# A change to a kernel

A Trainium2 kernel in raw Bass. Each change is traced through the code before it is run; then its result is given, and at the end why.

## The inputs

From the reference program:

~~~python
D_MODEL = 1024
BATCH = 1
SEQ = 1024
DEPTH = 1
CHUNK = 64
ATTN_HEAD_DIM = 64
ATTN_HEADS = (D_MODEL // 2) // ATTN_HEAD_DIM
ATTN_WIDTH = ATTN_HEADS * ATTN_HEAD_DIM
LEFT_CHUNKS = 8
BAND_CHUNKS = LEFT_CHUNKS + 1
REL_CLIP = 128
DN_HEAD_DIM = 128
DN_HEADS = (D_MODEL - ATTN_WIDTH) // DN_HEAD_DIM
DN_WIDTH = DN_HEADS * DN_HEAD_DIM
CONV_K = 4
FFN_HIDDEN = -(-8 * D_MODEL // (3 * 256)) * 256
IN_COLS = 3 * ATTN_WIDTH + 4 * DN_WIDTH + 2 * DN_HEADS
EPS = 1e-6
kernel_name = 'hymba_chunked_attn_gated_deltanet_block'
_drawn_inputs = setup_inputs
def setup_inputs(seed: int = 0) -> dict:
    key = jax.random.key(seed)
    ks = jax.random.split(key, 17)
    f32 = jnp.float32
    def nrm(k, shape, scale):
        return jax.random.normal(k, shape, f32) * scale
    def gain(k, n):
        return 1.0 + 0.01 * jax.random.normal(k, (DEPTH, n), f32)
    x = jax.random.normal(ks[0], (BATCH, SEQ, D_MODEL), f32)
    dt = jnp.exp(jax.random.uniform(ks[9], (DEPTH, DN_HEADS), f32, math.log(1e-3), math.log(1e-1)))
    return {
        'x': x,
        'norm_mix_g': gain(ks[1], D_MODEL),
        'w_in': nrm(ks[2], (DEPTH, D_MODEL, IN_COLS), D_MODEL ** -0.5),
        'attn_q_norm_g': gain(ks[3], ATTN_HEAD_DIM),
        'attn_k_norm_g': gain(ks[4], ATTN_HEAD_DIM),
        'rel_bias': nrm(ks[5], (DEPTH, 2 * REL_CLIP + 1, ATTN_HEADS), 0.1),
        'attn_out_norm_g': gain(ks[6], ATTN_WIDTH),
        'conv_w': nrm(ks[7], (DEPTH, CONV_K, 3 * DN_WIDTH), CONV_K ** -0.5),
        'a_log': jnp.log(jax.random.uniform(ks[8], (DEPTH, DN_HEADS), f32, 1.0, 16.0)),
        'dt_bias': dt + jnp.log(-jnp.expm1(-dt)),
        'dn_out_norm_g': gain(ks[10], DN_HEAD_DIM),
        'w_out': nrm(ks[11], (DEPTH, D_MODEL, D_MODEL), D_MODEL ** -0.5),
        'norm_ffn_g': gain(ks[12], D_MODEL),
        'w_gate': nrm(ks[13], (DEPTH, D_MODEL, FFN_HIDDEN), D_MODEL ** -0.5),
        'w_up': nrm(ks[14], (DEPTH, D_MODEL, FFN_HIDDEN), D_MODEL ** -0.5),
        'w_down': nrm(ks[15], (DEPTH, FFN_HIDDEN, D_MODEL), FFN_HIDDEN ** -0.5),
    }
def setup_inputs(seed=0):
    import zlib
    import numpy as np
    out = dict(_drawn_inputs(seed))
    spreads = {}
    factors = {'norm_mix_g': 4.31,
     'attn_q_norm_g': 7.999,
     'attn_k_norm_g': 8.0,
     'attn_out_norm_g': 64.0,
     'dn_out_norm_g': 31.357,
     'norm_ffn_g': 34.616,
     'rel_bias': 8.0}
    for name, (base, spread) in spreads.items():
        noise = np.random.default_rng([zlib.crc32(name.encode()), seed]).standard_normal(out[name].shape)
        drawn = base * np.exp(spread * noise) if base else spread * noise
        out[name] = __import__('jax').numpy.asarray(drawn.astype(out[name].dtype))
    for name, factor in factors.items():
        out[name] = (out[name] * factor).astype(out[name].dtype)
    return out
~~~

## The kernel

This version passes the check below. Parts that the changes do not touch are left out, as marked.

~~~python
from contextlib import ExitStack
import numpy as np
import concourse.bass as bass
from concourse import mybir
F32 = mybir.dt.float32
F32R = mybir.dt.float32r
ACT = mybir.ActivationFunctionType
ALU = mybir.AluOpType
ds = bass.ds
P = 128
T = 1024
D = 1024
NT = T // P
KT = D // P
HALF = 512
CHUNK = 64
DHA = 64
NHA = 8
NPAIR = NHA // 2
BAND = 5
KEYS = BAND * P
CLIP = 128
TILE_ORDER = (0, 7, 1, 6, 2, 5, 3, 4)
NHD = 4
CONV = 4
FFN = 2816
NF = FFN // P
EPS = 1e-6
NEG = -1e30
LEVELS = 7
DOUBLINGS = LEVELS - 1
Q0, K0, V0, DQ0, DK0, DV0, Z0, NPROJ = 0, 4, 8, 12, 16, 20, 24, 28
U_GATES, U_TILE = 0, 1
U_OUT = U_TILE + NPROJ
U_FFN = U_OUT + KT
N_UNITS = U_FFN + 3 * NF
# ... lines 37 to 40 left out
def down_unit(f):
    return U_FFN + 3 * f + 4 if not isinstance(f, int) or f < NF - 1 else N_UNITS - 1
def gate_unit(f):
    return U_FFN + 3 * f - 1 if not isinstance(f, int) or f > 0 else U_FFN
def up_unit(f):
    return U_FFN + 3 * f if not isinstance(f, int) or f > 0 else U_FFN + 1
def ge(eng, sem, value):
    if isinstance(value, int) and value <= 0:
        return
    eng.wait_ge(sem, value)
def at(t, per=1, plus=0):
    i, off = t
    return off * per + plus if i is None else i * (2 * per) + (off * per + plus)
def wait_apart(eng, sem, value, passed):
    if isinstance(value, int):
        ge(eng, sem, value)
    else:
        eng.wait_ge(sem, value)
        eng.sem_inc(passed, 1)
def hymba_block(nc, x, units, gain_mix, gain_q, gain_k, bias_rev, gain_att, conv_w, a_log, dt_bias,
                gain_dn, gain_ffn, bias_ext, bias_rows, out):
    with ExitStack() as ctx:
        def sb(name, shape, dt=F32, stack=ctx):
            return stack.enter_context(nc.sbuf_tensor(name, shape, dt))
        def sem(name):
            return ctx.enter_context(nc.semaphore(name))
# ... lines 67 to 71 left out
        level_mask = sb("level_mask", [P, LEVELS, P])
# ... lines 73 to 92 left out
        EXL = sb("EXL", [P, 2, NHD])
        RAW = sb("RAW", [P, 2, D])
        SPLIT = sb("SPLIT", [P, 2, 2, D], F32R)
        def overlapped(*layouts):
            got = []
            for layout in layouts:
                with ExitStack() as stack:
                    got.append([sb(n, s, d, stack) for n, s, d in layout])
            return got
# ... lines 102 to 109 left out
        with ExitStack() as stack:
            HT = sb("HT", [P, 2, KT, T], F32R, stack)
# ... lines 112 to 115 left out
        ctx.enter_context(nc.sbuf_tensor("region1", [P, 2 * KT * T], F32))
        _, QB, KA, VB, BIAS, SX, PT = att
        DG, DB, KS, EX, DD, BR, PP, WT, VNEW, OSQ, ORS, STATE, NL, KB, VBD, IN, QD, KD, UT, TT = dna
        WO = outs[0]
        HS, GG = ffn1
# ... lines 121 to 126 left out
        PROJ = proj_l[0]
        LO, X2, HI, gain_ffn_bc, FXN, FJUNK = late_l
        MIX = mix_l[0]
        SQS = sq_l[1]
        ctx.enter_context(nc.sbuf_tensor("region2", [P, NPROJ * T], F32))
        XIN = PROJ[:, 20:28, :]
        gain_mix_bc = PROJ[:, 19, :]
        XN = PROJ[:, 17:19, :]
        JUNK = PROJ[:, 16, :]
        EXT = PROJ[:, 15, :]
        ones, ones_pair = PROJ[:, 14, 0:P], PROJ[:, 14, P:2 * P]
        gtmp = PROJ[:, 14, 2 * P:2 * P + NT * NHD].rearrange("p (m h) -> p m h", h=NHD)
        SQ, RS, GT, VT = (PROJ[:, j, :] for j in (26, 27, 24, 25))
        ASQ, ARS = PROJ[:, V0:V0 + 2, :], PROJ[:, V0 + 2, :]
        ps = ctx.enter_context(nc.psum_tensor("ps", [P, 8, HALF], F32))
# ... lines 142 to 158 left out
        def bank_pair(slot, base=0):
            b = base + 2 * slot
            return ps[:, b:b + 2, :]
        def unit_dma(sp, j, slot):
            sp.dma_start(RAW[:, slot, :], units[j, :, :] if isinstance(j, int)
                         else units[ds(j, 1), :, :].rearrange("u p n -> (u p) n")).then_inc(raw_in[slot], 16)
        def unit_split(pool, slot, turn, used, j, dst=None):
            dst = SPLIT[:, slot, :, :] if dst is None else dst
            pool.wait_ge(raw_in[slot], 16 * turn)
            wait_apart(pool, unit_used, used, passed_pool)
            pool.tensor_copy(dst[:, 0, :], RAW[:, slot, :]).then_inc(hi_done, 1)
            pool.wait_ge(hi_done, j)
            pool.tensor_tensor(dst[:, 1, :], RAW[:, slot, :], dst[:, 0, :].bitcast(F32),
                               ALU.subtract).then_inc(split_done, 1)
        def norm_stats(act, w, src, junk, m):
            act.activation(junk, src, ACT.Square, accum_out=ssq[:, m:m + 1]).then_inc(nrm[w]["ssq"], 1)
            act.wait_ge(nrm[w]["ssq"], m + 1)
            act.activation(ssq[:, m:m + 1], ssq[:, m:m + 1], ACT.Sqrt, bias=eps_col[:, :],
                           scale=1.0 / D).then_inc(nrm[w]["root"], 1)
        def norm_hi(act, w, m, parts, base):
            act.wait_ge(nrm[w]["turned"], m + 1)
            act.activation(parts[0][:, :, m * P:(m + 1) * P],
                           bank_pair(m % 2, base).rearrange("p b (k c) -> p (b k) c", c=P),
                           ACT.Copy).then_inc(nrm[w]["hi"], 1)
        def norm_scale(dve, w, src, gain_bc, xn, m):
            dve.wait_ge(nrm[w]["root"], m + 1)
            dve.reciprocal(rstd[:, m:m + 1], ssq[:, m:m + 1]).then_inc(nrm[w]["rstd"], 1)
            dve.wait_ge(nrm[w]["rstd"], m + 1)
            ge(dve, nrm[w]["turned"], m - 1)
            dve.scalar_tensor_tensor(out=xn[:, m % 2, :], in0=src, scalar=rstd[:, m:m + 1],
                                     in1=gain_bc, op0=ALU.mult, op1=ALU.mult).then_inc(nrm[w]["xn"], 1)
        def norm_lo(dve, w, m, parts, base):
            dve.wait_ge(nrm[w]["hi"], m + 1)
            cols = slice(m * P, (m + 1) * P)
            dve.tensor_tensor(parts[1][:, :, cols], bank_pair(m % 2, base).rearrange("p b (k c) -> p (b k) c", c=P),
                              parts[0][:, :, cols].bitcast(F32), ALU.subtract).then_inc(nrm[w]["lo"], 1)
        def norm_turn(pe, w, xn, m, base):
            pe.wait_ge(nrm[w]["xn"], m + 1)
            ge(pe, nrm[w]["lo"], m - 1)
            for k in range(KT):
                mm = pe.transpose(ps[:, base + 2 * (m % 2) + k // 4, (k % 4) * P:(k % 4 + 1) * P],
                                  xn[:, m % 2, k * P:(k + 1) * P], ident[:, :])
            mm.then_inc(nrm[w]["turned"], 1)
        def columns_unit(pe, slot, bank, right, first=0, end=T):
            width = min(HALF, end - first)
            for k in range(KT):
                for part in range(2):
                    w = SPLIT[:, slot, part, k * P:(k + 1) * P]
                    for a in range(first, end, width):
                        for other in range(2 - part):
                            mm = pe.matmul(ps[:, bank + a // HALF, a % HALF:a % HALF + width], w,
                                           right[other][:, k, a:a + width],
                                           start=(k == 0 and part == 0 and other == 0),
                                           stop=(k == KT - 1 and part == 1))
            return mm
        def row_products(pe, bank, left, unit, first=True, last=True):
            for part in range(2):
                for dh in range(2):
                    for other in range(2 - part):
                        mm = pe.matmul(ps[:, bank + dh, :], left(part), unit[:, other, dh * HALF:(dh + 1) * HALF],
                                       start=(first and part == 0 and other == 0), stop=(last and part == 1))
            return mm
        def add_rows(dve, t, bank):
            row = X2[:, t, :].rearrange("p (b c) -> p b c", c=HALF)
            dve.tensor_tensor(row, ps[:, bank:bank + 2, :], row, ALU.add).then_inc(rows_added, 1)
        J = {n: sem("side_" + n) for n in ("sq", "split", "mm", "free", "rs", "normed", "q", "v", "q_gain", "ones")}
        A = {n: sem("att_" + n) for n in
             ("gt", "gt_turned", "masked", "scores", "biased", "prob", "turned", "pt", "pv", "inv", "scaled", "ao",
              "sq", "sums", "ln", "rs", "mix")}
        G = {n: sem("gate_" + n) for n in ("in", "act", "dve", "cum")}
        S = {n: sem("dn_" + n) for n in
# ... lines 230 to 232 left out
        C = [{n: sem(f"dn_half{c}_{n}") for n in ("p_mm", "p", "t_mm", "t", "u_mm", "u")} for c in range(2)]
        mix_hi, mix_lo = sem("mix_hi"), sem("mix_lo")
        F = {n: sem("ffn_" + n) for n in ("silu", "h", "hi", "lo")}
        NU = 2 * NT
        def unit_of(w):
            qb, s = TILE_ORDER[w // 2], w % 2
            nt = min(qb + 1, BAND)
            return qb, s, nt, qb + 1 - nt
        def heads(bank):
            return ps[:, bank, :].rearrange("p (h c) -> p h c", c=P)
        def half_heads(bank):
            return ps[:, bank, 0:2 * P].rearrange("p (h c) -> p h c", c=P)
        def over_heads(tile, n=NHD):
            return tile.unsqueeze(1).to_broadcast([P, n, P])
        def over_cols(col):
            return col.unsqueeze(2).to_broadcast([P, NHD, P])
        def tile_cols(t, m):
            return t[:, ds(m, 1), :].rearrange("p a h -> p (a h)")
        def flat(t):
            return t.rearrange("p h c -> p (h c)")
        def proj_tile(j):
            return PROJ[:, ds(j, 1), :].rearrange("p a c -> p (a c)")
        def proj_banks(j):
            return PROJ[:, ds(j, 1), :].rearrange("p a (b c) -> p (a b) c", c=HALF)
        def out_bank(t):
            return 2 * t if t < 4 else 2 * (t % 2)
        def down_bank(t):
            return (4, 6, 0)[t % 3]
        HTP = (HT[:, 0, :, :], HT[:, 1, :, :])
        FFN_NORM_ACT = [("stats", 0), ("stats", 1), ("stats", 2), ("stats", 3), ("hi", 0), ("hi", 1), ("stats", 4),
                        ("hi", 2), ("hi", 3), ("stats", 5), ("hi", 4), ("hi", 5), ("stats", 6), ("stats", 7),
                        ("hi", 6), ("hi", 7)]
        FFN_NORM_DVE = [("add", 0), ("add", 1), ("add", 2), ("add", 3), ("scale", 0), ("scale", 1), ("add", 4),
# ... lines 266 to 268 left out
        FFN_NORM_PE = {4: (0, 1), 5: (2, 3), 6: (4, 5), 7: (6,)}
        def slot_of(t):
            return (t[1] + U_TILE) % 2
        def tokens(t):
            return ds(at(t) * P, P)
        with nc.Block() as block:
# ... lines 275 to 311 left out
            def dn_pool(pool, t):
                p, m = t[1] % 2, at(t)
                ge(pool, S["rows"], m + FREE0)
                for diag, parts in ((DG, gparts), (DB, bparts)):
                    for part in range(2):
                        pool.tensor_tensor(diag[:, part, :, :], over_heads(ident[:, :]),
                                           over_cols(tile_cols(parts[:, part, :, :].bitcast(F32), m)),
                                           ALU.mult).then_inc(S["diag"], 1)
                wait_apart(pool, S["turned"], m + FREE0, passed_pool)
                pool.tensor_copy(KS[:, :, :], PROJ[:, DK0:DK0 + NHD, tokens(t)]).then_inc(S["ks"], 1)
                pool.wait_ge(A["ao"], NPAIR * NT + AO0)
                pool.wait_ge(S["sub"], at(t, 1, 1))
                pool.tensor_tensor(DD[:, :, :], DD[:, :, :], over_heads(causal[:, :]), ALU.add).then_inc(S["pre"], 1)
                pool.wait_ge(S["br"], at(t, 1, 1))
                pool.wait_ge(S["dec"], at(t, 1, 1))
                pool.tensor_tensor(BR[:, :, :], DD[:, :, :], BR[:, :, :], ALU.mult).then_inc(S["db"], 1)
                wait_apart(pool, S["new_mm"], at(t, 1, 1), passed_pool)
                pool.tensor_tensor(VBD[:, p, :, :], PROJ[:, DV0:DV0 + NHD, tokens(t)],
                                   over_cols(tile_cols(beta, m)), ALU.mult).then_inc(S["vb"], 1)
                pool.wait_ge(S["nl"], at(t, 1, 1))
                pool.tensor_tensor(UT[:, p, :, :], NL[:, p, :, :], over_heads(level_mask[:, 0, :]),
                                   ALU.mult).then_inc(S["u_masked"], 1)
                pool.wait_ge(S["u_masked"], at(t, 1, 1))
                pool.tensor_tensor(UT[:, p, :, :], UT[:, p, :, :], over_heads(ident[:, :]),
# ... lines 336 to 338 left out
                pool.tensor_tensor(QD[:, p, :, :], PROJ[:, DQ0:DQ0 + NHD, tokens(t)], EX[:, :, :],
                                   ALU.mult).then_inc(S["qd"], 1)
            @block.gpsimd
            def _(pool):
# ... lines 343 to 346 left out
                pool.memset(causal[:, :], 0.0).then_inc(const_step, 1)
                pool.memset(level_mask[:, :, :], 1.0).then_inc(const_step, 1)
                pool.memset(eps_col[:, :], EPS).then_inc(const_step, 1)
                pool.wait_ge(const_step, 7)
# ... lines 351 to 365 left out
                for lv in range(LEVELS):
# ... lines 367 to 377 left out
                    pool.wait_ge(const_step, n + 2)
                    pool.memset(blocks[:, :, 0 if lv == 0 else 1, :], 0.0).then_inc(const_step if lv < LEVELS - 1 else consts, 1)
                    n += 3
                first_late = U_OUT + 1
# ... lines 382 to 412 left out
            def side_scale(act, t, n, width):
                act.wait_ge(J["mm"], at(t, 1, 1))
                ge(act, J["normed"], at(n, 1, FREE0))
                act.activation(RS.rearrange("p (b c) -> p b c", c=HALF), bank_pair(0), ACT.Ln,
                               bias=eps_col[:, :], scale=1.0 / width).then_inc(J["free"], 1)
                act.wait_ge(J["free"], at(t, 1, 1 + FREE0))
                act.activation(RS, RS, ACT.Exp, scale=-0.5).then_inc(J["rs"], 1)
            def side_square(act, t, n, done, count):
                wait_apart(act, done, count, passed_act)
                wait_apart(act, J["split"], at(n, 2, FREE0), passed_act)
                act.activation(SQ, proj_tile(at(t)), ACT.Square).then_inc(J["sq"], 1)
            def plain_tile(act, t):
                wait_apart(act, unit_used, at(t, 1, U_TILE + 1), passed_act)
                act.activation(proj_banks(at(t)), bank_pair(slot_of(t), 4), ACT.Copy).then_inc(banks_free, 1)
            def conv_tile(act, t, dst, before=None):
                wait_apart(act, unit_used, at(t, 1, U_TILE + 1), passed_act)
                act.activation(proj_banks(at(t)), bank_pair(slot_of(t), 4), ACT.Copy,
                               scale=taps[:, ds(at(t, 1, -DQ0), 1), CONV - 1]).then_inc(conv_first, 1)
                if before is not None:
                    before()
                wait_apart(act, banks_free, at(t, 1, U_TILE + 1 + BANKS0), passed_act)
                act.activation(dst, proj_tile(at(t)), ACT.Silu).then_inc(proj_final, 1)
            def conv_square(act, t):
                side_square(act, t, back(t, 4), proj_final, at(t, 1, 1 - DQ0))
            def back(t, by):
                return (t[0], t[1] - by)
            def att_pt(dve, i, u):
                nt = unit_of(u % NU)[2]
                c = i * (2 * NU)
                dve.wait_ge(A["turned"], c + (u + 1))
                if u >= 2:
                    dve.wait_ge(A["pv"], c + (u - 1))
                dve.tensor_copy(PT[:, u % 2, 0:nt * P], ps[:, 4:6, :].rearrange("p b c -> p (b c)")[:, 0:nt * P]
                                ).then_inc(A["pt"], 1)
            def dn_act_rows(act, t):
                act.wait_ge(S["rows"], at(t, 1, 1 + FREE0))
                ge(act, S["qd"], at(t))
                ge(act, S["exl"], at(t))
                act.activation(EX[:, :, :], heads(4), ACT.Exp).then_inc(S["ex"], 1)
                ge(act, S["nl"], at(t))
                act.activation(BR[:, :, :], heads(5), ACT.Copy).then_inc(S["br"], 1)
                act.wait_ge(S["pre"], at(t, 1, 1))
                act.activation(DD[:, :, :], DD[:, :, :], ACT.Exp).then_inc(S["dec"], 1)
            def dn_act_kd(act, t):
                act.wait_ge(S["ex"], at(t, 1, 1))
                ge(act, S["st"], at(t, 4))
                act.activation(EXL[:, t[1] % 2, :], EX[:, :, P - 1:P].rearrange("p h a -> p (h a)"),
                               ACT.Copy).then_inc(S["exl"], 1)
                act.wait_ge(S["turned"], at(t, 1, 1 + FREE0))
                ge(act, S["kb"], at(t, 1, 1))
                act.wait_ge(S["kv_mm"], at(t, 1, 1))
                for h in range(NHD):
                    act.activation(KD[:, t[1] % 2, h, :], ps[:, 4, h * P:(h + 1) * P], ACT.Copy,
                                   scale=DD[:, h, P - 1:P]).then_inc(S["kd"], 1)
            def dn_act_t(act, t):
                act.wait_ge(S["u_turned"], at(t, 1, 1))
                act.activation(TT[:, t[1] % 2, :, :], heads(5), ACT.Copy).then_inc(S["t_first"], 1)
            def dn_act_wt(act, t):
                ge(act, S["new_mm"], at(t, 1, USED0))
                for c in range(2):
                    act.wait_ge(S["wt_mm"], at(t, 2, c + 1))
                    act.activation(WT[:, 2 * c:2 * c + 2, :], half_heads(2 * c + 1), ACT.Copy).then_inc(S["wt"], 1)
            def dn_act_new(act, t):
                act.wait_ge(S["new_mm"], at(t, 1, 1 + USED0))
                ge(act, S["kv_mm"], at(t, 1, USED0))
                act.activation(VNEW[:, :, :], heads(6), ACT.Copy).then_inc(S["new"], 1)
            def dn_act_out(act, t):
                act.wait_ge(S["out_mm"], at(t, 1, 1 + USED0))
                ge(act, S["osum"], at(t, 1, FREE0))
                act.activation(OSQ[:, :, :], heads(7), ACT.Square).then_inc(S["osq"], 1)
                act.wait_ge(S["osum"], at(t, 1, 1 + FREE0))
                ge(act, S["mixed"], at(t, 1, FREE0))
                act.activation(ORS[:, :, :], heads(6), ACT.Ln, bias=eps_col[:, :],
                               scale=1.0 / P).then_inc(S["oln"], 1)
                act.wait_ge(S["oln"], at(t, 1, 1 + FREE0))
                act.activation(ORS[:, :, :], ORS[:, :, :], ACT.Exp, scale=-0.5).then_inc(S["ors"], 1)
            def dn_act(act, t, before, after):
                if after:
                    dn_act_rows(act, (t[0], t[1] + 1))
                if before:
                    dn_act_new(act, back(t, 1))
                    dn_act_out(act, back(t, 1))
                if after:
                    dn_act_kd(act, (t[0], t[1] + 1))
                    dn_act_t(act, (t[0], t[1] + 1))
                dn_act_wt(act, t)
            def ffn_act(act, f, par):
                act.wait_ge(unit_used, gate_unit(f) + 1)
                act.activation(GG[:, par, :].rearrange("p (b c) -> p b c", c=HALF), bank_pair(0),
                               ACT.Silu).then_inc(F["silu"], 1)
                act.wait_ge(F["h"], f + 1)
                if not isinstance(f, int) or f >= 2:
                    act.wait_ge(unit_used, down_unit(f - 2) + 1)
                act.activation(HS[:, par, 0, :], GG[:, par, :], ACT.Copy).then_inc(F["hi"], 1)
# ... lines 507 to 536 left out
                def qk_tile(t):
                    plain_tile(act, t)
                    side_scale(act, back(t, 1), back(t, 1), DHA)
                    side_square(act, t, t, banks_free, at(t, 1, U_TILE + 1 + BANKS0))
# ... lines 541 to 553 left out
                def dn_qk_tile(t):
                    conv_tile(act, t, proj_tile(at(t)), lambda: side_scale(act, back(t, 1), back(t, 5), 1))
                    conv_square(act, t)
# ... lines 557 to 600 left out
                def att_square(j):
                    ge(act, A["sums"], j - 1)
                    act.activation(ASQ[:, j % 2, :], PROJ[:, j, :], ACT.Square).then_inc(A["sq"], 1)
# ... lines 604 to 646 left out
            def side_split(dve, t, n):
                dve.wait_ge(J["sq"], at(n, 1, 1))
                ge(dve, J["mm"], at(t))
                dve.tensor_copy(SQS[:, 0, :], SQ).then_inc(J["split"], 1)
                dve.wait_ge(J["split"], at(n, 2, 1 + FREE0))
                dve.tensor_tensor(SQS[:, 1, :], SQ, SQS[:, 0, :].bitcast(F32), ALU.subtract).then_inc(J["split"], 1)
            def side_norm(dve, t, n, scalar):
                dve.wait_ge(J["rs"], at(n, 1, 1))
                dve.scalar_tensor_tensor(out=proj_tile(at(t)), in0=proj_tile(at(t)), scalar=scalar, in1=RS,
                                         op0=ALU.mult, op1=ALU.mult).then_inc(J["normed"], 1)
            def side_back(dve, j):
                dve.wait_ge(J["mm"], j + 1)
                dve.tensor_copy(PROJ[:, j, :].rearrange("p (b c) -> p b c", c=HALF), bank_pair(0)
                                ).then_inc(J["free"], 1)
            def conv_taps(dve, t):
                dve.wait_ge(conv_first, at(t, 1, 1 - DQ0))
                for d in range(1, CONV):
                    y = PROJ[:, ds(at(t), 1), d:T].rearrange("p a c -> p (a c)")
                    if d > 1:
                        dve.wait_ge(conv_tap, at(t, 2, d - 1 - 2 * DQ0))
                    dve.scalar_tensor_tensor(
                        out=y, in0=bank_pair(slot_of(t), 4).rearrange("p b c -> p (b c)")[:, 0:T - d],
                        scalar=taps[:, ds(at(t, 1, -DQ0), 1), CONV - 1 - d], in1=y,
                        op0=ALU.mult, op1=ALU.add).then_inc(conv_tap if d < CONV - 1 else banks_free, 1)
            def dn_dve_sub(dve, t):
                dve.wait_ge(S["ex"], at(t, 1, 1))
                ge(dve, S["kd"], at(t, 4))
                ge(dve, S["in"], at(t))
                dve.tensor_tensor(DD[:, :, :], heads(4), over_cols(tile_cols(gcum, at(t))),
                                  ALU.subtract).then_inc(S["sub"], 1)
            def dn_dve_gram(dve, t):
                p = t[1] % 2
                dve.wait_ge(S["gram"], at(t, 1, 1))
                dve.wait_ge(S["dec"], at(t, 1, 1))
                dve.wait_ge(S["out_mm"], at(t, 1, 1))
                dve.tensor_tensor(IN[:, p, :, :], heads(5), DD[:, :, :], ALU.mult).then_inc(S["in"], 1)
                dve.wait_ge(S["db"], at(t, 1, 1))
                dve.scalar_tensor_tensor(out=NL[:, p, :, :], in0=heads(4), scalar=-1.0, in1=BR[:, :, :],
                                         op0=ALU.mult, op1=ALU.mult).then_inc(S["nl"], 1)
            def dn_dve_kb(dve, t):
                dve.wait_ge(S["turned"], at(t, 1, 1 + FREE0))
                dve.tensor_tensor(KB[:, t[1] % 2, :, :], heads(4), over_cols(tile_cols(nbeg, at(t))),
                                  ALU.mult).then_inc(S["kb"], 1)
            def dn_dve_st(dve, t):
                dve.wait_ge(S["kv_mm"], at(t, 1, 1 + USED0))
                dve.wait_ge(S["exl"], at(t, 1, 1))
                dve.wait_ge(S["st"], at(t, 4, 4))
                for h in range(NHD):
                    dve.scalar_tensor_tensor(out=STATE[:, h, :], in0=STATE[:, h, :],
                                             scalar=EXL[:, t[1] % 2, h:h + 1], in1=ps[:, 6, h * P:(h + 1) * P],
                                             op0=ALU.mult, op1=ALU.add).then_inc(S["st"], 1)
            def dn_dve_out(dve, t):
                dve.wait_ge(S["ors"], at(t, 1, 1))
                dve.scalar_tensor_tensor(out=ORS[:, :, :], in0=heads(7), scalar=gdn_col[:, 0:1],
                                         in1=ORS[:, :, :], op0=ALU.mult, op1=ALU.mult).then_inc(S["of"], 1)
                dve.wait_ge(S["of"], at(t, 1, 1 + FREE0))
                dve.tensor_tensor(MIX[:, 4:8, tokens(t)], ORS[:, :, :], PROJ[:, Z0:Z0 + 4, tokens(t)],
                                  ALU.mult).then_inc(S["mixed"], 1)
            def mix_lo_of(dve, k):
                dve.wait_ge(mix_hi, k + 1)
                dve.tensor_tensor(LO[:, k, :], MIX[:, k, :], HI[:, k, :].bitcast(F32), ALU.subtract).then_inc(mix_lo, 1)
            def att_norm(dve, j):
                dve.wait_ge(A["rs"], 1)
                dve.scalar_tensor_tensor(out=MIX[:, j, :], in0=PROJ[:, j, :], scalar=gain_att_col[:, j:j + 1],
                                         in1=ARS, op0=ALU.mult, op1=ALU.mult).then_inc(A["mix"], 1)
            def dn_dve(dve, t, before, after, norm=False):
                p = t[1] % 2
                nxt = (t[0], t[1] + 1)
                for lv in range(1, LEVELS):
                    for c in range(2):
                        dve.wait_ge(C[c]["p_mm"], at(t, DOUBLINGS, lv))
                        dve.tensor_tensor(PP[:, 2 * c:2 * c + 2, :], half_heads(2 * c),
                                          over_heads(level_mask[:, lv, :], 2), ALU.mult).then_inc(C[c]["p"], 1)
                    if lv == 3 and after:
                        dn_dve_gram(dve, nxt)
                    if lv == 5 and after:
                        dn_dve_kb(dve, nxt)
                    for c in range(2):
                        if lv < LEVELS - 1:
                            tt = TT[:, p, 2 * c:2 * c + 2, :]
                            dve.wait_ge(C[c]["t_mm"], at(t, DOUBLINGS - 1, lv))
                            if lv > 1:
                                dve.wait_ge(C[c]["t"], at(t, DOUBLINGS - 1, lv - 1))
                            dve.tensor_tensor(tt, half_heads(2 * c + 1), tt, ALU.add).then_inc(C[c]["t"], 1)
                    for c in range(2):
                        ut = UT[:, p, 2 * c:2 * c + 2, :]
                        dve.wait_ge(C[c]["u_mm"], at(t, DOUBLINGS, lv))
                        if lv < LEVELS - 1:
                            dve.tensor_copy(ut, half_heads(2 * c + 1)).then_inc(C[c]["u"], 1)
                        else:
                            dve.wait_ge(C[c]["u"], at(t, DOUBLINGS, lv - 1))
                            dve.tensor_tensor(ut, half_heads(2 * c), ut, ALU.add).then_inc(C[c]["u"], 1)
                    if lv in (1, 2, 3, 5) and not after:
                        mix_lo_of(dve, (1, 2, 3, 5).index(lv))
                    if lv in (2, 3, 5, 6) and norm:
                        att_norm(dve, (2, 3, 5, 6).index(lv))
                    if lv == 1 and after:
                        dn_dve_sub(dve, nxt)
                    if lv == 4 and before:
                        dn_dve_st(dve, back(t, 1))
                    if lv == 6 and before:
                        dn_dve_out(dve, back(t, 1))
            def ffn_dve(dve, f, par, adds):
                dve.wait_ge(F["silu"], f + 1)
                dve.wait_ge(unit_used, up_unit(f) + 1)
                half = GG[:, par, :].rearrange("p (b c) -> p b c", c=HALF)
                dve.tensor_tensor(half, bank_pair(1), half, ALU.mult).then_inc(F["h"], 1)
                if adds:
                    for t in range(2):
                        ffn_add(dve, f - 1, t)
                dve.wait_ge(F["hi"], f + 1)
                if not isinstance(f, int) or f >= 2:
                    dve.wait_ge(unit_used, down_unit(f - 2) + 1)
                dve.tensor_tensor(HS[:, par, 1, :], GG[:, par, :], HS[:, par, 0, :].bitcast(F32),
                                  ALU.subtract).then_inc(F["lo"], 1)
                if adds:
                    for t in range(2, NT):
                        ffn_add(dve, f - 1, t)
            def ffn_add(dve, f, t):
                if t < NT - 1:
                    dve.wait_ge(rows_done, (f + 1) * (NT - 1) + (t + 1))
                else:
                    dve.wait_ge(unit_used, down_unit(f) + 1)
                add_rows(dve, t, down_bank(t))
            def out_add(dve, t):
                dve.wait_ge(x_in[t], 32)
                if t < NT - 1:
                    dve.wait_ge(rows_done, t + 1)
                else:
                    dve.wait_ge(unit_used, U_FFN)
                add_rows(dve, t, out_bank(t))
            @block.vector
            def _(dve):
# ... lines 780 to 811 left out
                dve.scalar_tensor_tensor(out=gstep[:, :, :], in0=gstep[:, :, :], scalar=-1.0,
                                         in1=alog_row[:, :].unsqueeze(1).to_broadcast([P, NT, NHD]),
                                         op0=ALU.mult, op1=ALU.mult).then_inc(G["dve"], 1)
                dve.tensor_scalar(gq_col[:, :], gq_col[:, :], float(DHA) ** -0.5, None, ALU.mult).then_inc(J["q_gain"], 1)
                dve.wait_ge(J["q_gain"], 1)
                def attention_qk(t, gain):
                    side_split(dve, t, t)
                    side_norm(dve, back(t, 1), back(t, 1), gain[:, 0:1])
# ... lines 820 to 840 left out
                dve.scalar_tensor_tensor(out=nbeg[:, :, :], in0=nbeg[:, :, :], scalar=-1.0, in1=beta[:, :, :],
                                         op0=ALU.mult, op1=ALU.mult).then_inc(G["dve"], 1)
                side_split(dve, (None, DQ0), (None, DQ0 - 4))
                def dn_qk(t, scale, split=True):
                    conv_taps(dve, t)
                    side_norm(dve, back(t, 1), back(t, 5), scale)
                    if split:
                        side_split(dve, t, back(t, 4))
# ... lines 849 to 862 left out
                with dve.Fori(0, NPAIR // 2) as i:
                    dve.tensor_copy(KA[:, 0, :], proj_tile(i * 2 + K0)).then_inc(J["q"], 1)
                    dve.tensor_copy(QB[:, 0, :], proj_tile(i * 2 + Q0)).then_inc(J["q"], 1)
                    for u in range(2 * NU + 3):
# ... lines 867 to 873 left out
                        if u < 2 * NU:
                            slot = u // NU
                            qb, s, nt, kb0 = unit_of(u % NU)
                            if u % NU == 0:
                                dve.wait_ge(bias_in[slot], i * 16 + 16)
                                two = slice(2 * slot, 2 * slot + 2)
                                dve.memset(BIAS[CHUNK:P, two, 0:CHUNK], NEG).then_inc(A["masked"], 1)
                                dve.memset(BIAS[0:CHUNK, two, KEYS - CHUNK:KEYS], NEG).then_inc(A["masked"], 1)
                                dve.wait_ge(A["masked"], i * 4 + (2 * slot + 2))
                            wait_apart(dve, A["scores"], c + (u + 1), passed_dve)
                            if u >= 4:
# ... lines 885 to 902 left out
                dn_dve_kb(dve, (None, 0))
                dve.wait_ge(S["t_first"], 1)
                dn_dve(dve, (None, 0), False, True)
                dn_dve(dve, (None, 1), True, True, True)
# ... lines 907 to 931 left out
            def project(pe, t):
                pe.wait_ge(split_done, at(t, 1, U_TILE + 1))
                pe.wait_ge(banks_free, at(t, 1, U_TILE + 1))
                columns_unit(pe, slot_of(t), 4 + 2 * slot_of(t), HTP).then_inc(unit_used, 1)
            def side_sum(pe, t, n, which):
                pe.wait_ge(J["split"], at(n, 2, 2 + FREE0))
                ge(pe, J["free"], at(t, 1, FREE0))
                for th in range(2):
                    for part in range(2):
                        mm = pe.matmul(ps[:, th, :], which[:, :], SQS[:, part, th * HALF:(th + 1) * HALF],
                                       start=(part == 0), stop=(part == 1))
                mm.then_inc(J["mm"], 1)
            def side_turn(pe, j, ready, count):
                pe.wait_ge(ready, count)
                pe.wait_ge(J["free"], j + FREE0)
                for m in range(NT):
                    mm = pe.transpose(ps[:, m // 4, (m % 4) * P:(m % 4 + 1) * P], VT[:, m * P:(m + 1) * P], ident[:, :])
                mm.then_inc(J["mm"], 1)
# ... lines 950 to 962 left out
            def att_turn(pe, i, u):
                nt = unit_of(u % NU)[2]
                pe.wait_ge(A["scaled"], i * (2 * NU) + (u + 1))
                if u >= 1:
                    pe.wait_ge(A["pt"], i * (2 * NU) + u)
                for j in range(nt):
                    mm = pe.transpose(ps[:, 4 + j // 4, (j % 4) * P:(j % 4 + 1) * P], SX[:, u % 4, j * P:(j + 1) * P],
                                      ident[:, :])
                mm.then_inc(A["turned"], 1)
# ... lines 972 to 984 left out
            def dn_pe_rows(pe, t):
                ge(pe, S["kb"], at(t))
                ge(pe, S["kd"], at(t, 4))
                ge(pe, S["t_first"], at(t))
                pe.wait_ge(S["diag"], at(t, 4, 4))
                for bank, diag in ((4, DG), (5, DB)):
                    for part in range(2):
                        mm = pe.matmul(ps[:, bank, :], ones_r[:, :], flat(diag[:, part, :, :]),
                                       start=(part == 0), stop=(part == 1))
                mm.then_inc(S["rows"], 1)
            def dn_pe_gram(pe, t):
                pe.wait_ge(S["ks"], at(t, 1, 1))
                pe.wait_ge(S["sub"], at(t, 1, 1))
                pe.wait_ge(S["br"], at(t, 1, 1))
                for h in range(NHD):
                    for bank, first in ((4, DK0), (5, DQ0)):
                        mm = pe.matmul(ps[:, bank, h * P:(h + 1) * P], KS[:, h, :], PROJ[:, first + h, tokens(t)],
                                       start=True, stop=True)
                mm.then_inc(S["gram"], 1)
            def dn_pe_turn(pe, t):
                pe.wait_ge(S["nl"], at(t, 1, 1))
                for h in range(NHD):
                    mm = pe.transpose(ps[:, 4, h * P:(h + 1) * P], KS[:, h, :], ident[:, :])
                mm.then_inc(S["turned"], 1)
            def dn_pe_t(pe, t):
                pe.wait_ge(S["u_first"], at(t, 1, 1))
                pe.wait_ge(S["in"], at(t, 1, 1))
                for h in range(NHD):
                    mm = pe.transpose(ps[:, 5, h * P:(h + 1) * P], UT[:, t[1] % 2, h, :], ident[:, :])
                mm.then_inc(S["u_turned"], 1)
            def dn_pe_new(pe, t):
                p = t[1] % 2
                pe.wait_ge(S["wt"], at(t, 2, 2))
                pe.wait_ge(S["vb"], at(t, 1, 1))
                pe.wait_ge(S["st"], at(t, 4, 4))
                ge(pe, S["oln"], at(t, 1, FREE0))
                pe.wait_ge(A["ln"], 1)
                for h in range(NHD):
                    o = ps[:, 6, h * P:(h + 1) * P]
                    pe.matmul(o, UT[:, p, h, :], VBD[:, p, h, :], start=True, stop=False)
                    mm = pe.matmul(o, WT[:, h, :], STATE[:, h, :], start=False, stop=True)
                mm.then_inc(S["new_mm"], 1)
            def dn_pe_out(pe, t):
                p = t[1] % 2
                pe.wait_ge(S["new"], at(t, 1, 1))
                pe.wait_ge(S["qd"], at(t, 1, 1))
                ge(pe, S["of"], at(t, 1, FREE0))
                for h in range(NHD):
                    o = ps[:, 7, h * P:(h + 1) * P]
                    pe.matmul(o, STATE[:, h, :], QD[:, p, h, :], start=True, stop=False)
                    mm = pe.matmul(o, VNEW[:, h, :], IN[:, p, h, :], start=False, stop=True)
                mm.then_inc(S["out_mm"], 1)
            def dn_pe_kv(pe, t):
                pe.wait_ge(S["kd"], at(t, 4, 4))
                for h in range(NHD):
                    mm = pe.matmul(ps[:, 6, h * P:(h + 1) * P], KD[:, t[1] % 2, h, :], VNEW[:, h, :],
                                   start=True, stop=True)
                mm.then_inc(S["kv_mm"], 1)
            def dn_pe_osum(pe, t):
                pe.wait_ge(S["osq"], at(t, 1, 1))
                pe.wait_ge(S["st"], at(t, 4, 8))
                pe.matmul(ps[:, 6, :], ones_r[:, :].bitcast(F32), flat(OSQ[:, :, :]), start=True, stop=True).then_inc(S["osum"], 1)
            def att_sum(pe, j):
                pe.wait_ge(A["sq"], j + 1)
                for th in range(2):
                    mm = pe.matmul(ps[:, 6 + th, :], ones_r[:, :].bitcast(F32), ASQ[:, j % 2, th * HALF:(th + 1) * HALF],
                                   start=(j == 0), stop=(j == 3))
                mm.then_inc(A["sums"], 1)
            def dn_pe(pe, t, before, after):
                p = t[1] % 2
                prev, nxt = (t[0], t[1] - 1), (t[0], t[1] + 1)
                for lv in range(1, LEVELS):
                    for c in range(2):
                        if lv == 1:
                            pe.wait_ge(S["t_first"], at(t, 1, 1))
                            ge(pe, C[c]["u"], at(t, DOUBLINGS))
                        else:
                            pe.wait_ge(C[c]["t"], at(t, DOUBLINGS - 1, lv - 1))
                        for h in range(2):
                            mm = pe.matmul(ps[:, 2 * c, h * P:(h + 1) * P], NL[:, p, 2 * c + h, :],
                                           TT[:, p, 2 * c + h, :], start=True, stop=True)
                        mm.then_inc(C[c]["p_mm"], 1)
                    if lv == 1 and after:
                        dn_pe_rows(pe, nxt)
                    if lv == 2 and after:
                        dn_pe_gram(pe, nxt)
                    if lv == 3 and before:
                        dn_pe_out(pe, prev)
                    if lv == 4 and before:
                        dn_pe_kv(pe, prev)
                    if lv == 5 and before:
                        dn_pe_osum(pe, prev)
                    if lv == 6 and after:
                        dn_pe_t(pe, nxt)
                    if 3 <= lv and not before:
                        att_sum(pe, lv - 3)
                    for c in range(2):
                        pe.wait_ge(C[c]["p"], at(t, DOUBLINGS, lv))
                        if lv == 1:
                            ge(pe, S["wt"], at(t, 2))
                        else:
                            pe.wait_ge(C[c]["u"], at(t, DOUBLINGS, lv - 1))
                        for h in range(2):
                            if lv < LEVELS - 1:
                                bank, left, right = 2 * c + 1, UT[:, p, 2 * c + h, :], PP[:, 2 * c + h, :]
                            else:
                                bank, left, right = 2 * c, PP[:, 2 * c + h, :], UT[:, p, 2 * c + h, :]
                            mm = pe.matmul(ps[:, bank, h * P:(h + 1) * P], left, right, start=True, stop=True)
                        mm.then_inc(C[c]["t_mm" if lv < LEVELS - 1 else "u_mm"], 1)
                    if lv < LEVELS - 1:
                        for c in range(2):
                            pe.wait_ge(C[c]["t"], at(t, DOUBLINGS - 1, lv))
                            for h in range(2):
                                mm = pe.transpose(ps[:, 2 * c + 1, h * P:(h + 1) * P], TT[:, p, 2 * c + h, :],
                                                  ident[:, :])
                            mm.then_inc(C[c]["u_mm"], 1)
                    if lv == 1 and before:
                        dn_pe_new(pe, prev)
                    if lv == 4 and after:
                        dn_pe_turn(pe, nxt)
                pe.wait_ge(S["kb"], at(t, 1, 1))
                for c in range(2):
                    pe.wait_ge(C[c]["u"], at(t, DOUBLINGS, DOUBLINGS))
                    for h in range(2):
                        mm = pe.matmul(ps[:, 2 * c + 1, h * P:(h + 1) * P], KB[:, p, 2 * c + h, :],
                                       UT[:, p, 2 * c + h, :], start=True, stop=True)
                    mm.then_inc(S["wt_mm"], 1)
            def ffn_pe(pe, f, par, slot):
                pe.wait_ge(F["silu"], f)
                pe.wait_ge(rows_added, f * NT - 2)
                pe.wait_ge(split_done, gate_unit(f) + 1)
                columns_unit(pe, slot, 0, (HI, LO)).then_inc(unit_used, 1)
                pe.wait_ge(F["h"], f)
                pe.wait_ge(split_done, up_unit(f) + 1)
                columns_unit(pe, 1 - slot, 2, (HI, LO)).then_inc(unit_used, 1)
                down_pe(pe, f - 1, 1 - par, slot)
            def down_pe(pe, f, par, slot):
                pe.wait_ge(F["hi"], f + 1)
                pe.wait_ge(F["lo"], f + 1)
                pe.wait_ge(split_done, down_unit(f) + 1)
                for t in range(NT):
                    if t < 2:
                        pe.wait_ge(rows_added, f * NT + (NT - 1 + t))
                    elif t == 2:
                        pe.wait_ge(F["silu"], f + 1 if isinstance(f, int) and f == NF - 1 else f + 2)
                    else:
                        pe.wait_ge(rows_added, f * NT + (NT + t - 2))
                    row_products(pe, down_bank(t), lambda part: HS[:, par, part, t * P:(t + 1) * P],
                                 SPLIT[:, slot, :, :]).then_inc(rows_done if t < NT - 1 else unit_used, 1)
            def out_pe(pe, k, t):
                pe.wait_ge(mix_lo, k + 1)
                pe.wait_ge(split_done, U_OUT + k + 1)
                unit = SPLIT[:, (U_OUT + k) % 2, :, :] if k < 2 else WO[:, k - 2, :, :]
                mm = row_products(pe, out_bank(t), lambda part: (HI, LO)[part][:, k, t * P:(t + 1) * P], unit,
                                  first=(k == 0), last=(k == KT - 1))
                if t == NT - 1:
                    mm.then_inc(unit_used, 1)
                elif k == KT - 1:
                    mm.then_inc(rows_done, 1)
            @block.tensor
            def _(pe):
# ... lines 1146 to 1170 left out
                pe.matmul(ps[:, 3, 0:NT * NHD], tri[:, :], gstep[:, :, :].rearrange("p m h -> p (m h)"),
                          start=True, stop=True).then_inc(G["cum"], 1)
                for j in range(V0 + 1, V0 + 5):
                    project(pe, (None, j))
# ... lines 1175 to 1213 left out
                pe.wait_ge(S["kd"], NHD * NT)
                pe.wait_ge(S["t_first"], NT)
                for k in range(4):
                    for t in range(3):
# ... lines 1218 to 1230 left out
                for t in range(4, NT):
                    pe.wait_ge(rows_added, t - 3 if t < 6 else t - 1)
                    for k in range(KT):
                        out_pe(pe, k, t)
# ... lines 1235 to 1254 left out
    def columns(w, j):
        c = w[:, j * P:(j + 1) * P]
        if c.shape[1] < P:
            c = np.concatenate([c, np.zeros((D, P - c.shape[1]), w.dtype)], axis=1)
        return c.reshape(KT, P, P).transpose(1, 0, 2).reshape(P, D)
    def rows(w, j):
        return w[j * P:(j + 1) * P, :]
# ... lines 1262 to 1268 left out
def kernel(x, norm_mix_g, w_in, attn_q_norm_g, attn_k_norm_g, rel_bias, attn_out_norm_g, conv_w, a_log, dt_bias,
# ... lines 1270 to 1288 left out
    args = {n: nc.dram_tensor(n, a.shape, F32, kind="ExternalInput").ap() for n, a in arrays.items()}
    bias_ext = nc.dram_tensor("bias_ext", (NHA, 6 * P), F32, kind="Internal").ap()
    bias_rows = nc.dram_tensor("bias_rows", (NPAIR, 2, P, KEYS), F32, kind="Internal").ap()
    out = nc.dram_tensor("out", (T, D), F32, kind="ExternalOutput").ap()
# ... lines 1293 to 1296 left out
~~~

## The check

Each version is built for the chip and then run in the instruction-level simulator with its race detector on. The run must end, and the outputs must be finite and agree with the reference within bounds. A version can fail by a data race, a semaphore race, a deadlock, NaN or inf, wrong values, a read of memory that it has not written, or a refusal by the build. The simulator fills memory that was never written with NaN and refuses most reads of bytes that still belong to an earlier tile. The race detector takes semaphore waits and drains, with what follows from them, as order. Queue order serves between TensorE's matmuls and transposes, except in the row-tile case below; on another engine it does not order a compute instruction's write after an earlier compute instruction's read, whatever the distance. It also counts as data races, when nothing orders them, two engines on one PSUM bank and 32-partition quadrant, reads included; two matmuls from different row tiles of one tiling mode into one bank and quadrant; and two Pool instructions in which different Q7 cores both read or both write the same 16 partitions, the cores being counted from each operand's start partition. A wait on an engine's compute instruction covers its earlier compute instructions. Most reads of SBUF or PSUM bytes last written under another tensor's name are refused, padding included.

## Change 1, to the kernel above

~~~diff
--- before.py
+++ after.py
@@ -712,13 +712,19 @@
             def dn_dve(dve, t, before, after, norm=False):
                 p = t[1] % 2
                 nxt = (t[0], t[1] + 1)
+                def masked(lv, c):
+                    dve.wait_ge(C[c]["p_mm"], at(t, DOUBLINGS, lv))
+                    dve.tensor_tensor(PP[:, 2 * c:2 * c + 2, :], half_heads(2 * c),
+                                      over_heads(level_mask[:, lv, :], 2), ALU.mult).then_inc(C[c]["p"], 1)
+                masked(1, 0)
+                masked(1, 1)
                 for lv in range(1, LEVELS):
-                    for c in range(2):
-                        dve.wait_ge(C[c]["p_mm"], at(t, DOUBLINGS, lv))
-                        dve.tensor_tensor(PP[:, 2 * c:2 * c + 2, :], half_heads(2 * c),
-                                          over_heads(level_mask[:, lv, :], 2), ALU.mult).then_inc(C[c]["p"], 1)
+                    if lv == 2 and after:
+                        dn_dve_sub(dve, nxt)
                     if lv == 3 and after:
                         dn_dve_gram(dve, nxt)
+                    if lv == 4 and before:
+                        dn_dve_st(dve, back(t, 1))
                     if lv == 5 and after:
                         dn_dve_kb(dve, nxt)
                     for c in range(2):
@@ -733,17 +739,12 @@
                         dve.wait_ge(C[c]["u_mm"], at(t, DOUBLINGS, lv))
                         if lv < LEVELS - 1:
                             dve.tensor_copy(ut, half_heads(2 * c + 1)).then_inc(C[c]["u"], 1)
+                            masked(lv + 1, c)
                         else:
                             dve.wait_ge(C[c]["u"], at(t, DOUBLINGS, lv - 1))
                             dve.tensor_tensor(ut, half_heads(2 * c), ut, ALU.add).then_inc(C[c]["u"], 1)
-                    if lv in (1, 2, 3, 5) and not after:
-                        mix_lo_of(dve, (1, 2, 3, 5).index(lv))
                     if lv in (2, 3, 5, 6) and norm:
                         att_norm(dve, (2, 3, 5, 6).index(lv))
-                    if lv == 1 and after:
-                        dn_dve_sub(dve, nxt)
-                    if lv == 4 and before:
-                        dn_dve_st(dve, back(t, 1))
                     if lv == 6 and before:
                         dn_dve_out(dve, back(t, 1))
             def ffn_dve(dve, f, par, adds):
@@ -1053,17 +1054,23 @@
             def dn_pe(pe, t, before, after):
                 p = t[1] % 2
                 prev, nxt = (t[0], t[1] - 1), (t[0], t[1] + 1)
+                def l_t(lv, c):
+                    if lv == 1:
+                        pe.wait_ge(S["t_first"], at(t, 1, 1))
+                        ge(pe, C[c]["u"], at(t, DOUBLINGS))
+                    else:
+                        pe.wait_ge(C[c]["t"], at(t, DOUBLINGS - 1, lv - 1))
+                    for h in range(2):
+                        mm = pe.matmul(ps[:, 2 * c, h * P:(h + 1) * P], NL[:, p, 2 * c + h, :],
+                                       TT[:, p, 2 * c + h, :], start=True, stop=True)
+                    mm.then_inc(C[c]["p_mm"], 1)
+                l_t(1, 0)
+                l_t(1, 1)
                 for lv in range(1, LEVELS):
-                    for c in range(2):
-                        if lv == 1:
-                            pe.wait_ge(S["t_first"], at(t, 1, 1))
-                            ge(pe, C[c]["u"], at(t, DOUBLINGS))
-                        else:
-                            pe.wait_ge(C[c]["t"], at(t, DOUBLINGS - 1, lv - 1))
-                        for h in range(2):
-                            mm = pe.matmul(ps[:, 2 * c, h * P:(h + 1) * P], NL[:, p, 2 * c + h, :],
-                                           TT[:, p, 2 * c + h, :], start=True, stop=True)
-                        mm.then_inc(C[c]["p_mm"], 1)
+                    if lv == 2 and before:
+                        dn_pe_new(pe, prev)
+                    if lv == 5 and after:
+                        dn_pe_turn(pe, nxt)
                     if lv == 1 and after:
                         dn_pe_rows(pe, nxt)
                     if lv == 2 and after:
@@ -1098,10 +1105,7 @@
                                 mm = pe.transpose(ps[:, 2 * c + 1, h * P:(h + 1) * P], TT[:, p, 2 * c + h, :],
                                                   ident[:, :])
                             mm.then_inc(C[c]["u_mm"], 1)
-                    if lv == 1 and before:
-                        dn_pe_new(pe, prev)
-                    if lv == 4 and after:
-                        dn_pe_turn(pe, nxt)
+                            l_t(lv + 1, c)
                 pe.wait_ge(S["kb"], at(t, 1, 1))
                 for c in range(2):
                     pe.wait_ge(C[c]["u"], at(t, DOUBLINGS, DOUBLINGS))
~~~

### Trace

1. The hunks in diff order.
 - DVE head: `masked(lv, c)` is factored out (PSUM bank 2c, PP, `p_mm`, `p`). Level 1 is issued up front. `dn_dve_sub` moves to the start of level 2 and `dn_dve_st` to the start of level 4.
 - DVE tail: `masked(lv + 1, c)` follows each `u` copy. The old places of sub and st go, and so does `if lv in (1, 2, 3, 5) and not after: mix_lo_of(...)` (LO, HI, MIX, `mix_hi`, `mix_lo`).
 - PE head: `l_t(lv, c)` is factored out (bank 2c, NL, TT). Level 1 is issued up front. `dn_pe_new` moves to the start of level 2 and `dn_pe_turn` to the start of level 5.
 - PE tail: `l_t(lv + 1, c)` follows each transpose. The old places of new and turn go.

2. Counts of `p_mm` and `p`. Up front, `l_t(1, 0)` and `l_t(1, 1)` give 6t+1 on each half. The tail runs for lv = 1..5 and adds levels 2..6, so each half ends at 6t+6. DVE does `masked(1, ·)` up front and `masked(lv + 1, c)` for lv 1..5, also six. The waits `at(t, DOUBLINGS, lv)` keep their values. For t=0, `p` passes through 1,2,...,6. No count is lost here.

3. Does an early `l_t(lv + 1, c)` overwrite bank 2c while DVE reads it? At lv=1, PE has passed `pe.wait_ge(C[c]["p"], at(t, DOUBLINGS, lv))`, so the masked read of bank 2c is complete. TT of level 1 is awaited by `C[c]["t"] >= lv` both before the transpose and inside `l_t`. At lv=5, `l_t(6, c)` writes bank 2c, `masked(6, c)` reads it, and the final product into bank 2c waits for `p >= 6`. For the next tile, `ge(pe, C[c]["u"], at(t, DOUBLINGS))` waits for the last add out of bank 2c. This closes without a race.

4. PP. `masked(2, 0)` overwrites PP[0:2], which PE read in the level 1 product. DVE waits `p_mm >= 2`, incremented by a PE matmul after that product, and a wait on an engine's compute instruction covers its earlier compute instructions. Is there a cycle between halves? PE order is transpose 0, `l_t(2,0)`, transpose 1, `l_t(2,1)`. DVE order is t-add 0, t-add 1, u copy 0, masked 0, u copy 1, masked 1. PE needs only `t` in that stretch. This closes.

5. `dn_dve_sub(nxt)` at the start of level 2. It waits for `ex`, which ACT makes from the rows matmuls PE issues at level 1. PE at level 2 runs `dn_pe_new(prev)` and then `dn_pe_gram(nxt)`, which waits `sub` and `br`. DVE reaches sub after `masked(2, 1)`, and its `l_t(2, 1)` was issued by PE at the end of level 1. The first middle trip, t=1 with nxt=2, shows no loop. `dn_pe_new(0)` waits `wt`, `vb` and `st >= 4`, all from earlier trips. Pool's `vb` for nxt waits on `new_mm`, whose base is partly left out; PE issues new earlier relative to level 6, where Pool's result is needed. This closes on the printed waits.

6. `dn_dve_st(prev)` at the start of level 4 waits `kv_mm`. PE issues `dn_pe_kv(prev)` at its level 4, before the level 4 products, and that needs only `kd`. Before it comes `dn_pe_out(prev)` at level 3, which waits `new` from ACT. ACT runs `dn_act_rows(nxt)` first. Its `dec` needs `pre`, hence `sub`, already issued at DVE level 2. DVE's gram at level 3 waits `out_mm`, issued by PE before the level 3 products. STATE is rewritten after `kv_mm`, a later PE instruction than the out matmuls that read it. This closes.

7. `dn_pe_turn(nxt)` at level 5 waits `nl`, which DVE gives at level 3, and DVE's `dn_dve_kb` at level 5 waits `turned`. PE issues turn before osum and before the level 5 products. DVE has finished level 4 and `masked(5, ·)` by then, whose PE producers sit at the end of PE level 4. Bank 4 was last read by the NL instruction that `nl` covers. This closes.

8. The removed `mix_lo_of`. Who else converts rows 0..3 of LO? In the printed code its calls are only those inside `dn_dve` with `not after`, for lv 1, 2, 3, 5, giving k = 0, 1, 2, 3. The index list has four entries and the calls ran once, for the last tile. No added line writes LO[:, k, :] or increments `mix_lo`. Lines 907 to 931 are left out and may call it for other k, most naturally 4..7, which depend on the delta half `MIX[:, 4:8, ...]`. The diff does not touch them, so no replacement for k = 0..3 was inserted.

9. Who needs it? `out_pe` begins with `pe.wait_ge(mix_lo, k + 1)`. It reads `(HI, LO)[part][:, k, t * P:(t + 1) * P]` for both parts. Each `mix_lo_of` gives exactly one increment. Before the change, four came from `dn_dve`, and the waits run to k = 7, value 8. With rows 4..7 alone converted elsewhere, `mix_lo` stops at 4. The printed loop `for t in range(4, NT): ... for k in range(KT): out_pe(pe, k, t)` waits for `mix_lo >= 8`, so PE can never pass it.

10. Could a bad read come before the stop? If PE could pass `mix_lo >= 1` on an increment meant for k = 4, it would read LO[:, 0, :], never written under that name, and fail by that read instead. Row 4 of MIX is complete only after the last tile's `dn_dve_out`, which waits `ors`, behind `osum`, behind the PE matmul `dn_pe_osum` for tile 7.

11. Where PE issues that tail is left out (1175 to 1213 and 1218 to 1230). The printed loop waits `S["kd"] >= NHD * NT` and `S["t_first"] >= NT`, which free banks 4 and 5, and starts `for k in range(4): for t in range(3):`. Its output banks 0 to 5 avoid banks 6 and 7, where the last tile's new, out and osum go. That layout fits a tail interleaved with the k = 0..3 products. With any of the tail behind the first `out_pe(0, 0)`, PE waits for `mix_lo >= 1`, DVE waits for `ors`, ACT waits for `osum`, and `osum` sits behind PE's wait. Everything stops with `mix_lo` at 0. The exact placement is not printed. If the tail came wholly first, the unwritten LO read of step 10 would be met instead.

12. Weighing. The reordering of the levels (steps 2 to 7) holds. The fault is the dropped low-part conversion of MIX rows 0..3 with its four `mix_lo` increments. A short count against `pe.wait_ge(mix_lo, k + 1)` follows under the natural reading of the hidden DVE lines. A pass would need hidden lines to convert all eight rows, which would have made the removed ones redundant. The forecast is a deadlock at the output projection, with the unwritten LO read as the alternative.

Verdict before the run: it deadlocks (chance of passing: 4 in 100).

### Result

The version deadlocked.

~~~text
DeadlockException: Deadlock detected!
simulate(): machine quiescent with 5 timeline(s) still parked — deadlock:
  Core 0: PE waits for DVE, DVE waits for PE.
  The program has branches, so an instruction said to be still to come may never run.
  Core 0: PE is stuck at I-6020 (EventSemaphore, just before kernel.py:218): mix_lo (Sem227) is 0 and must be >= 1. DVE I-3106 (TensorTensor, kernel.py:707) would add 1, but comes 7 instructions after I-3096, where DVE is stuck; 3 more instructions would add to it.
  Core 0: DVE is stuck at I-3096 (EventSemaphore, just before kernel.py:695): dn_kv_mm (Sem206) is 9 and must be >= 10. PE I-6058 (Matmult, kernel.py:1041) would add 1, but comes 33 instructions after I-6020, where PE is stuck.
  Core 0: PL is stuck at I-421 (EventSemaphore, just before kernel.py:169): dn_mixed (Sem213) is 8 and must be >= 9. DVE I-3104 (TensorTensor, kernel.py:703) would add 1, but comes 6 instructions after I-3096, where DVE is stuck.
  Core 0: SP is stuck at I-7367 (FusedRegOps, just before kernel.py:163): split_done (Sem126) is 33 and must be >= 34. PL I-424 (TensorTensor, kernel.py:171) would add 1, but comes 2 instructions after I-421, where PL is stuck; 9 more instructions would add to it.
  Core 0: ACT is stuck at I-1249 (EventSemaphore, just before kernel.py:482): dn_out_mm (Sem205) is 9 and must be >= 10. PE I-6053 (Matmult, kernel.py:1036) would add 1, but comes 29 instructions after I-6020, where PE is stuck.
~~~

## Trying a fix

Steps 8, 9 and 11 found it: PE is stuck with `mix_lo` at 0, needing 1, while DVE waits for `dn_kv_mm` 10, behind PE. The repair must restore the four `mix_lo_of` calls, at their old place before `att_norm`.

~~~diff
--- before.py
+++ after.py
@@ -744,4 +744,6 @@
                             dve.wait_ge(C[c]["u"], at(t, DOUBLINGS, lv - 1))
                             dve.tensor_tensor(ut, half_heads(2 * c), ut, ALU.add).then_inc(C[c]["u"], 1)
+                    if lv in (1, 2, 3, 5) and not after:
+                        mix_lo_of(dve, (1, 2, 3, 5).index(lv))
                     if lv in (2, 3, 5, 6) and norm:
                         att_norm(dve, (2, 3, 5, 6).index(lv))
~~~

Rows 0 to 3 of LO are written again in the last tile and raise `mix_lo` by four, before DVE's wait for the tail's `kv_mm`. DVE now waits for `mix_hi` after the masks of level lv + 1, so PE can get at least as far as before and no new cycle appears. The moved levels stay as the change set them. The remaining risk is a race in them that the deadlock hid, which the printed waits make unlikely. Chance of passing: 91 in 100.

The patched version passed the check.

The run confirms that the restored calls end the deadlock and that nothing hidden behind it fails; the patched version was not run on a chip. The patch cures the fault: rows 0 to 3 of LO are converted again and counted. It adds no order beyond the old calls' waits and gives up only their removal; the moved levels stay. Before the run, "no new cycle appears" rested on left-out lines, since the producer of `mix_hi` is not printed; the pass bears it out.

## Why change 1 failed

The rule comes from the code and the message: a wait needs an increment that is not queued behind that wait's own dependants. Before the change, the four calls in the last `dn_dve` stood ahead of the last tile's `dn_dve_st` on DVE, so PE could start its output products. A chip would hang too, since the hang page of the Trainium skill lists unsatisfiable semaphore waits as a cause.

The trace in hindsight. The forecast was right. Steps 8 and 9 decided it, with step 11 for the cycle.

Step 9 is false in "`mix_lo` stops at 4": the message shows 0, because the four increments left are queued behind DVE's own stop. Step 11 is false in "DVE waits for `ors`, ACT waits for `osum`": DVE stops earlier, at `kv_mm`, and ACT at `out_mm`. Its "with `mix_lo` at 0" is right.

Steps 8 and 11 leaned on left-out lines. The message settles both: four conversions remain elsewhere, and the PE matmuls that raise `dn_out_mm` and `dn_kv_mm` to 10 for the last tile are queued behind PE's stop in `out_pe`. The unwritten LO read of step 10 was not met. The patched version keeps the reordering and passes, so the simulator finds no fault in the moves of steps 2 to 7.

To carry over. When a loop is reordered and calls in it are moved, list each call removed from the old places and find its new place. For one not found, count its semaphore's remaining increments against each of the consumer's waits, and see where they stand in the queue.
